# A change to a kernel

A Trainium2 kernel in raw Bass. Each change is traced through the code before it is run; then its result is given, and at the end why.

## The inputs

From the reference program:

~~~python
D_MODEL = 1024
BATCH = 1
SEQ = 512
DEPTH = 1
HEAD_DIM = 64
DIL_CONFIGS = ((128, 1), (512, 4), (2048, 16))
N_DIL_GROUPS = 3
DIL_HEADS = 4
DIL_WIDTH = DIL_HEADS * HEAD_DIM
MOBA_HEADS = 8
MOBA_WIDTH = MOBA_HEADS * HEAD_DIM
MOBA_BLOCK = 256
MOBA_TOPK = 3
MOBA_QCHUNK = 16
RMS_EPS = 1e-6
NEG_INF = -1e30
SPLIT_SIZES = (N_DIL_GROUPS * 3 * DIL_WIDTH, DIL_WIDTH, 3 * MOBA_WIDTH, MOBA_WIDTH, D_MODEL, D_MODEL)
IN_COLS = N_DIL_GROUPS * 3 * DIL_WIDTH + DIL_WIDTH + 4 * MOBA_WIDTH + 2 * D_MODEL
kernel_name = 'hybrid_dilated_moba_gated'
_drawn_inputs = setup_inputs
def setup_inputs(seed: int = 0) -> dict:
    key = jax.random.key(seed)
    ks = jax.random.split(key, 8)
    x = jax.random.normal(ks[0], (BATCH, SEQ, D_MODEL), jnp.float32)
    norm_g = 1.0 + 0.05 * jax.random.normal(ks[1], (DEPTH, D_MODEL), jnp.float32)
    w_in = jax.random.normal(ks[2], (DEPTH, D_MODEL, IN_COLS), jnp.float32) * D_MODEL ** -0.5
    b_merge = 0.1 * jax.random.normal(ks[3], (DEPTH, 2 * D_MODEL), jnp.float32)
    w_pa = jax.random.normal(ks[4], (DEPTH, DIL_WIDTH, D_MODEL), jnp.float32) * DIL_WIDTH ** -0.5
    w_pb = jax.random.normal(ks[5], (DEPTH, MOBA_WIDTH, D_MODEL), jnp.float32) * MOBA_WIDTH ** -0.5
    w_out = jax.random.normal(ks[6], (DEPTH, D_MODEL, D_MODEL), jnp.float32) * D_MODEL ** -0.5
    final_g = 1.0 + 0.05 * jax.random.normal(ks[7], (D_MODEL,), jnp.float32)
    return {'x': x, 'norm_g': norm_g, 'w_in': w_in, 'b_merge': b_merge,
            'w_pa': w_pa, 'w_pb': w_pb, 'w_out': w_out, 'final_g': final_g}
def setup_inputs(seed=0):
    import zlib
    import numpy as np
    out = dict(_drawn_inputs(seed))
    spreads = {}
    factors = {'norm_g': 3.942, 'b_merge': 8.0}
    for name, (base, spread) in spreads.items():
        noise = np.random.default_rng([zlib.crc32(name.encode()), seed]).standard_normal(out[name].shape)
        drawn = base * np.exp(spread * noise) if base else spread * noise
        out[name] = jnp.asarray(drawn.astype(out[name].dtype))
    for name, factor in factors.items():
        out[name] = (out[name] * factor).astype(out[name].dtype)
    return out
~~~

## The kernel

This version passes the check below. Parts that the changes do not touch are left out, as marked.

~~~python
from contextlib import ExitStack
import concourse.bass as bass
from concourse import mybir
import numpy as np
F32 = mybir.dt.float32
F32R = mybir.dt.float32r
I32 = mybir.dt.int32
ALU = mybir.AluOpType
ACT = mybir.ActivationFunctionType
AX = mybir.AxisListType
P = 128
SEQ = 512
D = 1024
TT = SEQ // P
KT_D = D // P
HD = 64
HU = 4
UW = HU * HD
EPS = 1e-6
BIG = 1e32
BAND, QUAD, HEX, FULL = range(4)
UNITS = [BAND, QUAD, HEX, FULL, FULL]
RESIDUE = (QUAD, HEX)
NU = len(UNITS)
NH = NU * HU
NDIL = 3
DIL = [1, 4, 16]
C_A = NDIL * 3 * UW
C_ZA = C_A
C_B = C_ZA + UW
C_ZB = C_B + 3 * 2 * UW
C_RA = C_ZB + 2 * UW
C_RB = C_RA + D
def slopes(n):
    return [float(np.float32(2.0 ** (-8.0 * (i + 1) / n))) for i in range(n)]
SLOPE = slopes(NDIL * HU) + slopes(2 * HU)
CHUNKS = []
# ... lines 38 to 44 left out
ND = D // P
for j in range(ND // 2):
    CHUNKS += [("ra", C_RA + 256 * j), ("rb", C_RB + 256 * j), ("y", 256 * j)]
NS = 2 * len(CHUNKS)
OUT_AT = len(CHUNKS) - 3
LOADS = [("w", c) for c in range(OUT_AT)] + [("out", 0), ("out", 1)] + \
        [("w", c) for c in range(OUT_AT, len(CHUNKS))] + [("out", 2), ("out", 3)]
NRAW = 3
FIRST_K = 4
HALVED = 2
WARM = 14
NRING = 4
SKEW = 8
APART = 64
RING = 2 * (2 * KT_D * P + APART)
LOAD_OF = {item: n for n, item in enumerate(LOADS)}
def step_kind(n):
    return CHUNKS[n // 2][0]
def unit_step(u, kind, j):
    return 2 * [c[0] for c in CHUNKS[:3 * (u + 1)]].index(kind, 3 * u) + j
def stacks_before(n):
    return 2 * sum(1 for m in range(n) if stacks(m))
def k_stacks_before(n):
    return 2 * sum(1 for m in range(n) if stacks(m) and step_kind(m) == "k")
def q_stacks_before(n):
    return 2 * sum(1 for m in range(n) if stacks(m) and step_kind(m) == "q")
def pbank(n):
    return n % 2
def stacks(n):
    return n < 6 * NU and step_kind(n) in "kq"
def last_user(n):
    return max([m for m in range(n) if m % 2 == n % 2 and step_kind(m) != "y"], default=None)
def in_residues(n):
    return n < 6 * NU and step_kind(n) == "v" and UNITS[n // 6] in (QUAD, HEX)
def residue_values_before(n):
    return sum(1 for m in range(n) if in_residues(m))
def taken_count(n):
    return sum(1 for m in range(n + 1)
               if m % 2 == n % 2 and step_kind(m) != "y" and not stacks(m) and not in_residues(m))
def ysteps(n):
    return sum(1 for m in range(n) if step_kind(m) == "y")
def fills(kind):
    if kind == FULL:
        return [(0, P * (i + 1), [(i, 0, 0, P * (i + 1))]) for i in range(TT)]
    if kind == BAND:
        return [(P, 512, [(0, P, 0, P), (1, 256, 0, 256)]),
                (0, 512, [(2, 0, P, 256), (3, 256, 2 * P, 256)])]
    return [(0, 256, [(i, 256 * (i % 2), P * i, P) for i in (2 * f, 2 * f + 1)]) for f in range(2)]
def prow(kind):
    if kind == FULL:
        return [(P * i * (i + 1) // 2, P * (i + 1)) for i in range(TT)]
    if kind == BAND:
        return [(P, P), (256, 256), (512, 256), (768, 256)]
    return [(P * i, P) for i in range(TT)]
def pfill(kind, f):
    if kind == FULL:
        return P * f * (f + 1) // 2
    return 256 * f if kind in RESIDUE else 512 * f
def blocks(kind):
    out = []
    for i, (at, n) in enumerate(prow(kind)):
        for b in range(n // P):
            kt = b if kind == FULL else (i - n // P + 1 + b if kind == BAND else i)
            out.append((i, kt, at + P * b))
    return sorted(out, key=lambda b: b[1]) if kind == FULL else out
T_KEYS = []
for _kt in range(TT):
    T_KEYS.append((sum(n for _, n in T_KEYS), max(SEQ - P * _kt, 256)))
T_ZERO = T_KEYS[-1][0]
T_FILL = 4 * P
T_WIDE = 3 * T_FILL
def minima(kind):
    if kind == FULL:
        return [(i, 1, i) for i in range(TT)]
    if kind == BAND:
        return [(0, 1, 0), (1, 1, 0), (2, 2, 1)]
    return [(0, TT, 1)]
GROUPS = [(i, 512 * e, 512) for i in range(TT) for e in range(2)]
GROUPS[-1:] = [(TT - 1, 512, 256), (TT - 1, 768, 256)]
def groups_of(i):
    return [g for g, (tile, _, _) in enumerate(GROUPS) if tile == i]
class Head:
    pass
HEADS = []
# ... lines 129 to 138 left out
TURN_BANK = []
# ... lines 140 to 143 left out
def bank_turns(b, fill):
    return TURN_BANK[:fill].count(b)
def scores_slot(h):
    return 6 * (h // HU + 1) + h % HU
SCORES = {scores_slot(h): h for h in range(NH)}
TURNS = {scores_slot(h) + 1: h for h in range(NH)}
VALUES = {scores_slot(h) + 2: h for h in range(NH)}
MISC = []
COEF = scores_slot(NDIL * HU - 1) + 2
COEF_END = COEF + 5
SCALED = [COEF + 6, COEF + 6, COEF + 7]
NTURN = 2
MISC += [(COEF + 7 + 2 * g + c, (c, g)) for g in range(NTURN) for c in range(2)]
LAST_MISC = scores_slot(NH - 1) + 2
GATED = [(LAST_MISC, "a", 0), (LAST_MISC, "b", 0), (LAST_MISC, "b", 1),
         (LAST_MISC + 1, "a", 1), (LAST_MISC + 1, "b", 2), (LAST_MISC + 1, "b", 3)]
def gated_in(slot):
    return [n for n, g in enumerate(GATED) if g[0] == slot]
def hybrid_layer_program(nc, x, norm_g, w_in, b_merge, w_pa, w_pb, w_out, final_g, out):
    stats_dram = nc.dram_tensor("stats_by_position", (SEQ, NDIL * 8), F32, kind="Internal").ap()
    top = ExitStack()
    with top:
        def sb(name, shape, dt, stack=top):
            return stack.enter_context(nc.sbuf_tensor(name, shape, dt))
        def sem(name):
            return top.enter_context(nc.semaphore(name))
# ... lines 170 to 181 left out
        d_hex = sb("d_hex", [P, P], F32)
        ident = sb("ident", [P, P], F32)
        vecs = sb("vecs", [24, P], F32)
        gb = sb("gb", [P, 24], F32)
        hbias = sb("hbias", [P, 16], F32)
        ss = sb("ss", [P, TT], F32)
        ss_part = sb("ss_part", [P, 2], F32)
        out_ss = sb("out_ss", [P, len(GROUPS)], F32)
        unread = sb("unread", [P, 1], F32)
        var = sb("var", [P, TT], F32)
        rvar = sb("rvar", [P, TT], F32)
        mean = sb("mean", [P, len(GROUPS)], F32)
        rms = sb("rms", [P, TT], F32)
        rstd = sb("rstd", [P, 2 * TT], F32)
        dstack = ExitStack()
        d_full = sb("d_full", [P, 512], F32, dstack)
        d_band = sb("d_band", [P, 512], F32, dstack)
        dstack.close()
        fg = sb("fg", [P, D], F32)
        hstack = ExitStack()
        hT_hi = sb("hT_hi", [P, KT_D, SEQ], F32R, hstack)
        hT_lo = sb("hT_lo", [P, KT_D, SEQ], F32R, hstack)
        xstack = ExitStack()
        xs = sb("xs", [P, TT, D], F32, xstack)
        squares = sb("squares", [P, TT, D], F32, xstack)
        xstack.close()
        astack = ExitStack()
        probs = sb("probs", [P, 2, 1280], F32, astack)
        KTs = sb("KTs", [P, HU, 2, SEQ], F32R, astack)
        QTs = sb("QTs", [P, HU, SEQ], F32R, astack)
        with ExitStack() as stack:
            V_even = sb("V_even", [P, TT, UW], F32, stack)
# ... lines 214 to 249 left out
        ps = top.enter_context(nc.psum_tensor("ps", [P, 8, 512], F32))
        def ybank(n):
            return SB if ysteps(n) % 2 == 0 else TB
        SB, TB, PVB, MB = 2, 4, 6, 7
        TURN_BANKS = [TB, TB + 1, MB]
        OUT_BANKS = [6, 7, 0, 1, 2, 3, 4, 5, 6]
        x_in = [sem(f"x_in{i}") for i in range(TT)]
        vec_in = sem("vec_in")
        fg_in = sem("fg_in")
        raw_in = [sem(f"raw_in{i}") for i in range(NRAW)]
        first_half_in = [sem(f"first_half_in{i}") for i in range(2)]
        const_step = sem("const_step")
        consts_ready = sem("consts_ready")
        squared = sem("squared")
        act_chain = sem("act_chain")
        dve_chain = sem("dve_chain")
        var_ready = sem("var_ready")
        rstd_ready = sem("rstd_ready")
        x_scaled = sem("x_scaled")
        x_scaled_low = sem("x_scaled_low")
        first_hi = sem("first_hi")
        first_lo = sem("first_lo")
        vecs_turned = sem("vecs_turned")
        gb_ready = sem("gb_ready")
        x_turned = sem("x_turned")
        hT_hi_ready = sem("hT_hi_ready")
# ... lines 276 to 327 left out
        w_in_t = w_in.rearrange("(k p) c -> p k c", p=P)
        w_pa_t = w_pa.rearrange("(k p) c -> p k c", p=P)
        w_pb_t = w_pb.rearrange("(k p) c -> p k c", p=P)
        w_out_t = w_out.rearrange("(k p) c -> p k c", p=P)
        x_t = x.rearrange("b (n p) d -> p (b n) d", p=P)
        out_t = out.rearrange("b (n p) d -> p (b n) d", p=P)
        def raw_waits(item, half=0):
            if item == ("w", 0):
                return first_half_in[half], 16
            n = LOAD_OF[item]
            count = 0
            for m in range(n % NRAW, n + 1, NRAW):
                k, c = LOADS[m]
                count += 0 if m == 0 else 32 if k == "w" and CHUNKS[c][0] == "y" else 16
            return raw_in[n % NRAW], count
        def halves_before(n):
            return (2 * sum(1 for k, _ in LOADS[:n + 1] if k == "w"),
                    2 * sum(1 for k, _ in LOADS[:n + 1] if k == "out"))
        def raw_half(n):
            slot = LOAD_OF[("w", n // 2)] % NRAW
            kt = 6 if step_kind(n) == "y" else KT_D
            return raw[:, slot, 0:kt * 256].rearrange("p (k c) -> p k c", k=kt)[:, :, P * (n % 2):P * (n % 2) + P], kt
        def ring_at(n):
            return KT_D * P * (n % NRING) + APART * (n % NRING // 2) + (SKEW if step_kind(n) == "v" else 0)
        def ring(t, n, kt):
            at = ring_at(n)
            return t[:, at:at + kt * P].rearrange("p (k c) -> p k c", k=kt)
        def raw_out(k):
            return raw[:, LOAD_OF[("out", k // 2)] % NRAW, D * (k % 2):D * (k % 2) + D]
        def wo(part, k):
            a, b = (wo_a_hi, wo_b_hi) if part == "hi" else (wo_a_lo, wo_b_lo)
            return a[:, k, :] if k < 5 else b[:, k - 5, :]
        def pair_ring(t, n):
            at = ring_at(n // 2 * 2)
            return t[:, at:at + 2 * KT_D * P].rearrange("p (j c) -> p j c", j=2)
        def residue_order(kind, t):
            return t if kind in (BAND, FULL) else t.rearrange("p (i r) -> p r i", r=TT)
        def residue_major(kind, t):
            return t if kind in (BAND, FULL) else t.rearrange("p (r i) -> p r i", r=TT)
        def nmin(h, i, n=1):
            if h.unit < NDIL:
                return stats[:, i:i + n, 8 * h.unit + h.local]
            return fmin[:, h.n - NDIL * HU, i:i + n]
        def row_sum(h, i):
            if h.unit < NDIL:
                return stats[:, i, 8 * h.unit + HU + h.local:8 * h.unit + HU + h.local + 1]
            return fsum[:, h.n - NDIL * HU, i:i + 1]
        def split_values(u):
            return V_split_odd if u % 2 else V_split_even
        def v_steps_before(n):
            return sum(1 for m in range(n) if step_kind(m) == "v" and UNITS[m // 6] == FULL)
        def turned_columns(t, f):
            t = t[:, T_FILL * f:T_FILL * f + T_FILL]
            return t if f < 2 else t.rearrange("p (a b c) -> p a b c", a=2, b=2)[:, :, 0, :]
        def halves(e):
            return slice(HD * e, HD * e + HD), slice(HD - HD * e, 2 * HD - HD * e)
        def before_in_place(n):
            last = HEADS[HU * (n // 6 - 1) + 2 * (n % 2) + 1]
            return last.s0 + len(last.fills)
        def turn_taken_wait(eng, fill):
            b = TURN_BANK[fill]
            eng.wait_ge(turn_taken[b], bank_turns(b, fill + 1))
        def proj_taken_wait(eng, n):
            if stacks(n) and step_kind(n) == "k":
                eng.wait_ge(k_low, k_stacks_before(n) + 2)
            elif stacks(n):
                eng.wait_ge(stacked, q_stacks_before(n) + 2)
            elif in_residues(n):
                eng.wait_ge(v_rows_ready, residue_values_before(n) + 1)
            else:
                eng.wait_ge(proj_taken[pbank(n)], taken_count(n))
        block = top.enter_context(nc.Block())
        @block.sync
        def _(sp):
            for i in range(TT):
                sp.dma_start(xs[:, i, :], x_t[:, i, :]).then_inc(x_in[i], 16)
            def place_values(u):
                V = V_odd if u % 2 else V_even
                sp.wait_ge(v_rows_ready, 2 * u)
                sp.wait_ge(valued, HU * (u - 1))
                for t in range(TT):
                    sp.dma_start(V[32 * t:32 * t + 32, :, :],
                                 V_rows[:, t, :]).then_inc(v_placed, 16)
            def copy_keys(n):
                j = n % 2
                for e in range(2):
                    same, other = halves(e)
                    sp.wait_ge(k_low, k_stacks_before(n) + e + 1)
                    heads = KTs[:, 2 * j + e, :, :].bitcast(F32)
                    sp.dma_start(heads[other, :, :], heads[same, :, :]).then_inc(k_copied[j], 16)
            for n, (k, c) in enumerate(LOADS):
                for m in range(6 * NU):
# ... lines 420 to 424 left out
                if n == NRAW:
                    sp.wait_ge(first_lo, 1)
                if n >= NRAW:
                    ring_n, out_n = halves_before(n - NRAW)
                    sp.wait_ge(hi_ready, ring_n)
                    sp.wait_ge(lo_ready, ring_n)
                    if out_n:
                        sp.wait_ge(wo_hi_ready, out_n)
                        sp.wait_ge(wo_lo_ready, out_n)
                slot, s = raw[:, n % NRAW, :], raw_in[n % NRAW]
                if k == "out":
                    sp.dma_start(slot.rearrange("p (k c) -> p k c", k=2), w_out_t[:, 2 * c:2 * c + 2, :]).then_inc(s, 16)
                elif CHUNKS[c][0] == "y":
                    at = CHUNKS[c][1]
                    dst = slot[:, 0:6 * 256].rearrange("p (k c) -> p k c", k=6)
                    sp.dma_start(dst[:, 0:2, :], w_pa_t[:, :, at:at + 256]).then_inc(s, 16)
                    sp.dma_start(dst[:, 2:6, :], w_pb_t[:, :, at:at + 256]).then_inc(s, 16)
                else:
                    at = CHUNKS[c][1]
                    dst = slot.rearrange("p (k c) -> p k c", k=KT_D)
                    if n == 0:
                        sp.dma_start(dst[:, :, 0:P], w_in_t[:, :, at:at + P]).then_inc(first_half_in[0], 16)
                        sp.dma_start(dst[:, :, P:256], w_in_t[:, :, at + P:at + 256]).then_inc(first_half_in[1], 16)
                    else:
                        sp.dma_start(dst, w_in_t[:, :, at:at + 256]).then_inc(s, 16)
            sp.wait_ge(masked, _s)
            sp.dma_start(fg[:, :], final_g.partition_broadcast(P)).then_inc(fg_in, 16)
            sp.wait_ge(projected, NS - 2)
            for i in range(2):
                sp.dma_start(res[:, i, :], x_t[:, i, :]).then_inc(res_in[i], 16)
            for i in range(TT):
                for e, g in ((0, groups_of(i)[0]), (1, groups_of(i)[-1])):
                    half = slice(512 * e, 512 * e + 512)
                    sp.wait_ge(out_done, g + 1)
                    sp.dma_start(out_t[:, i, half], weighted[:, i % 2, half]).then_inc(stored[i % 2], 16)
                if i + 2 < TT:
                    sp.wait_ge(res_squared, groups_of(i)[-1] + 1)
                    sp.wait_ge(weighed, groups_of(i)[-1] + 1)
                    sp.dma_start(res[:, i % 2, :], x_t[:, i + 2, :]).then_inc(res_in[i % 2], 16)
            for b in range(2):
                sp.wait_ge(stored[b], 16 * TT)
        @block.gpsimd
        def _(pool):
            steps = [0]
            def link(ins):
                ins.then_inc(const_step, 1)
                steps[0] += 1
                pool.wait_ge(const_step, steps[0])
            link(nc.gpsimd.memset(ident[:], 0.0))
            nc.gpsimd.affine_select(out=ident[:], in_=ident[:], compare_op=ALU.not_equal, fill=1.0, base=0,
                                    pattern=[[-1, P]], channel_multiplier=1).then_inc(consts_ready, 1)
            pool.wait_ge(consts_ready, 1)
            def lows(n):
                pool.wait_ge(hi_ready, n + 1)
                s, count = raw_waits(("w", n // 2), n % 2)
                pool.wait_ge(s, count)
                if n >= NRING:
                    pool.wait_ge(projected, n - 2)
                src, kt = raw_half(n)
                nc.gpsimd.tensor_tensor(ring(w_lo, n, kt), src, ring(w_hi, n, kt).bitcast(F32),
                                        ALU.subtract).then_inc(lo_ready, 1)
# ... lines 486 to 498 left out
            link(nc.gpsimd.affine_select(out=d_quad[:], in_=d_quad[:], compare_op=ALU.is_ge, fill=BIG, base=0,
                                         pattern=[[-1, P]], channel_multiplier=1))
            nc.gpsimd.iota(d_hex[:].bitcast(I32), [[-1, P]], base=0, channel_multiplier=1).then_inc(consts_ready, 1)
            pool.wait_ge(consts_ready, 2)
            src, kt = raw_half(0)
            hi, lo = ring(w_hi, 0, kt), ring(w_lo, 0, kt)
            low_k, high_k = slice(0, FIRST_K), slice(FIRST_K, KT_D)
            pool.wait_ge(first_half_in[0], 16)
            nc.gpsimd.tensor_copy(hi[:, low_k, :], src[:, low_k, :]).then_inc(first_hi, 1)
            nc.gpsimd.tensor_copy(hi[:, high_k, :], src[:, high_k, :]).then_inc(hi_ready, 1)
            pool.wait_ge(hi_ready, 1)
            nc.gpsimd.tensor_tensor(lo[:, high_k, :], src[:, high_k, :], hi[:, high_k, :].bitcast(F32),
                                    ALU.subtract).then_inc(lo_ready, 1)
            pool.wait_ge(first_half_in[1], 16)
            src, kt = raw_half(1)
            nc.gpsimd.tensor_copy(ring(w_hi, 1, kt), src).then_inc(hi_ready, 1)
            def normalise(h):
                pool.wait_ge(frec_ready, h.n - NDIL * HU + 1)
                for i, (at, n) in enumerate(h.rows):
                    row = probs[:, h.n % 2, at:at + n]
                    nc.gpsimd.tensor_tensor(row, row, frec[:, h.n - NDIL * HU, i:i + 1].broadcast_to([P, n]),
                                            ALU.mult).then_inc(normed, 1)
            def scale_group(g):
                pool.wait_ge(values_taken, HU * (g + 1))
                pool.wait_ge(coef_ready, NDIL)
                o = o_dil[:, g, :, :].rearrange("p t (h c) -> p (t h) c", c=HD)
                c = coef[:, TT * g:TT * g + TT, :].rearrange("p t h -> p (t h)")
                nc.gpsimd.tensor_tensor(o, o, c.unsqueeze(2).broadcast_to([P, TT * HU, HD]),
                                        ALU.mult).then_inc(o_scaled, 1)
            def add_residue_groups():
                quad, hexa = (o_dil[:, g, :, :].rearrange("p t c -> p (t c)") for g in (QUAD, HEX))
                pool.wait_ge(o_scaled, NDIL)
                nc.gpsimd.tensor_tensor(quad, quad, hexa, ALU.add).then_inc(o_scaled, 1)
            for n in range(1, NS):
                if n - 2 in TURNS and HEADS[TURNS[n - 2]].kind == FULL:
# ... lines 534 to 539 left out
                    add_residue_groups()
        @block.tensor
        def _(pe):
            pe.wait_ge(consts_ready, 1)
            for _ in range(WARM):
                pe.matmul(ps[:, 0, 0:P], ident[:, :], ident[:, :], start=True, stop=True)
            for i in range(TT):
                if i < HALVED:
                    pe.wait_ge(x_scaled, i + 1)
                else:
                    pe.wait_ge(x_scaled_low, i - HALVED + 1)
                for k in range(KT_D):
                    if i >= HALVED and k == KT_D // 2:
                        pe.wait_ge(x_scaled, i + 1)
                    if i == 1 and k == 7:
                        pe.wait_ge(gb_ready, 1)
                    last = pe.transpose(ps[:, k, P * i:P * i + P], xs[:, i, P * k:P * k + P], ident[:, :])
                    if i == TT - 1:
                        last.then_inc(x_turned, 1)
                if i == 0:
                    pe.wait_ge(vec_in, 32)
                    pe.transpose(ps[:, 7, SEQ - 24:SEQ], vecs[:, :], ident[0:24, 0:24]).then_inc(vecs_turned, 1)
            def weights_wait(n):
                pe.wait_ge(hi_ready, n + 1)
                pe.wait_ge(lo_ready, n + 1)
            def term(out, k, kts, wh, wl, hh, hl, hh_count=0):
                if hh_count:
                    pe.wait_ge(hT_hi_ready, hh_count)
                pe.matmul(out, wh, hh, start=(k == 0), stop=False)
                pe.matmul(out, wl, hh, start=False, stop=False)
                if hh_count:
                    pe.wait_ge(hT_lo_ready, hh_count)
                return pe.matmul(out, wh, hl, start=False, stop=(k == kts - 1))
            def step_pieces(n):
# ... lines 574 to 593 left out
                def column_tile(k):
                    if n == 1 and k == 0:
                        pe.wait_ge(hT_lo_ready, 2)
                    if n == 0 and k == 0:
                        pe.wait_ge(hT_lo_ready, 1)
                    if n == 0 and k == FIRST_K:
                        weights_wait(0)
                    last = term(ps[:, pbank(n), :], k, KT_D, ring(w_hi, n, KT_D)[:, k, :],
                                ring(w_lo, n, KT_D)[:, k, :], hT_hi[:, k, :], hT_lo[:, k, :],
                                hh_count=k + 1 if n == 0 else 0)
                    if k == KT_D - 1:
                        last.then_inc(projected, 1)
                def value_rows(i, ks):
                    t = 2 * (n % 2) + i
                    for k in ks:
                        hh, hl = (h[:, k, P * t:P * t + P] for h in (hT_hi, hT_lo))
                        wh, wl = (pair_ring(w, n)[:, :, P * k:P * k + P] for w in (w_hi, w_lo))
                        o = ps[:, pbank(n), UW * i:UW * i + UW].rearrange("p (j c) -> p j c", j=2)
                        pe.matmul(o, hh, wh, start=(k == 0), stop=False)
                        pe.matmul(o, hl, wh, start=False, stop=False)
                        last = pe.matmul(o, hh, wl, start=False, stop=(k == KT_D - 1))
                    if i == 1 and ks[-1] == KT_D - 1:
                        last.then_inc(projected, 1)
                def branches(ks):
                    for k in ks:
                        b = k >= 2
                        last = term(ps[:, ybank(n) + b, :], k - 2 * b, 4 if b else 2, ring(w_hi, n, 6)[:, k, :],
                                    ring(w_lo, n, 6)[:, k, :], gat_hi[:, k, :], gat_lo[:, k, :])
                    if ks[-1] == 5:
                        last.then_inc(projected, 1)
# ... lines 624 to 633 left out
            def turn_misc(m, c, g):
                if m:
                    pe.wait_ge(misc_taken, m)
                if third_begun[0]:
                    pe.wait_ge(turn_taken[2], third_begun[0])
                misc_begun[0] += 1
                pe.wait_ge(o_scaled, 1 if g == BAND else NDIL + 1)
                for t in range(TT):
                    last = pe.transpose(ps[:, MB, P * t:P * t + P], o_dil[:, g, t, P * c:P * c + P], ident[:, :])
                last.then_inc(misc_ready, 1)
# ... lines 644 to 679 left out
            def values(h):
# ... lines 681 to 698 left out
                V = V_odd if h.unit % 2 else V_even
# ... lines 700 to 758 left out
        def _(act):
            def highs(n):
                s, count = raw_waits(("w", n // 2), n % 2)
                act.wait_ge(s, count)
                if n == 2:
                    act.wait_ge(hi_ready, 2)
                if n >= NRING:
                    act.wait_ge(projected, n - 2)
                src, kt = raw_half(n)
                nc.scalar.copy(ring(w_hi, n, kt), src).then_inc(hi_ready, 1)
            def wo_highs(k):
                s, count = raw_waits(("out", k // 2))
                act.wait_ge(s, count)
                if k == 0:
                    act.wait_ge(gated_lo, 6)
                    act.wait_ge(gated_hi, 6)
                if k == 5:
                    act.wait_ge(projected, NS - 2)
                nc.scalar.copy(wo("hi", k), raw_out(k)).then_inc(wo_hi_ready, 1)
            act.dma_start(vecs[0:8, :], norm_g.rearrange("l (k p) -> (l k) p", p=P)).then_inc(vec_in, 16)
            act.dma_start(vecs[8:24, :], b_merge.rearrange("l (k p) -> (l k) p", p=P)).then_inc(vec_in, 16)
            act.wait_ge(consts_ready, 1)
            nc.scalar.activation(unread[:], ident[:, 0:1], ACT.Sqrt)
            def square_rows(i, n):
                act.wait_ge(x_in[i], 16)
                nc.scalar.activation(squares[:, i, 0:n], xs[:, i, 0:n], ACT.Square,
                                     accum_out=ss[:, i:i + 1]).then_inc(squared, 1)
            def root(i):
                act.wait_ge(var_ready, i + 1)
                nc.scalar.activation(rstd[:, i:i + 1], rvar[:, i:i + 1], ACT.Sqrt).then_inc(rstd_ready, 1)
            def scale_low_half(i):
                act.wait_ge(rstd_ready, i + 1)
                half = xs[:, i, 0:D // 2]
                nc.scalar.activation(half, half, ACT.Copy, scale=rstd[:, i:i + 1]).then_inc(x_scaled_low, 1)
            for i in range(HALVED):
                square_rows(i, D)
                root(i)
            square_rows(2, D)
            square_rows(3, D // 2)
            for i in range(HALVED, TT):
                root(i)
            for i in range(HALVED, TT):
                scale_low_half(i)
            act.wait_ge(gb_ready, 1)
            for k in range(KT_D):
                act.wait_ge(x_turned, k + 1)
                nc.scalar.activation(hT_hi[:, k, :], ps[:, k, :], ACT.Copy,
                                     scale=gb[:, k:k + 1]).then_inc(hT_hi_ready, 1)
            def take_step(n):
                kind = step_kind(n)
                u, j = n // 6, n % 2
                src = ps[:, pbank(n), :]
                if kind in ("k", "q", "v"):
# ... lines 812 to 814 left out
                    if kind in "kq":
                        for e in range(2):
                            same, _ = halves(e)
                            dst = KTs[same, 2 * j + e, 0, :] if kind == "k" else QTs[same, 2 * j + e, :]
                            nc.scalar.activation(residue_major(UNITS[u], dst), residue_order(UNITS[u], src[same, :]),
                                                 ACT.Copy,
                                                 scale=HD ** -0.5 if kind == "q" else 1.0).then_inc(split_hi, 1)
                    else:
                        if UNITS[u] == FULL:
# ... lines 824 to 826 left out
                        elif UNITS[u] == BAND:
                            V = V_odd if u % 2 else V_even
# ... lines 829 to 834 left out
                elif kind == "z":
                    act.wait_ge(projected, n + 1)
                    nc.scalar.activation(zf[:, n - NZ0, :], src, ACT.Tanh, scale=0.5).then_inc(z_tanh, 1)
                elif kind in ("ra", "rb"):
                    act.wait_ge(projected, n + 1)
# ... lines 840 to 845 left out
                    nc.scalar.activation(gate[:, 2 * b + j, :], src, ACT.Tanh, scale=0.5,
                                         bias=hbias[:, 8 * b + c:8 * b + c + 1]).then_inc(proj_taken[pbank(n)], 1)
            def take_turns(h):
                for f in range(h.tfills):
                    if h.kind == FULL:
# ... lines 851 to 854 left out
                        if f == 2:
                            src = src.rearrange("p (a c) -> p a c", a=2)
                        nc.scalar.copy(dst, src).then_inc(turned_hi, 1)
                    elif (h.t0 + f) % 2 == 0:
                        act.wait_ge(turned, h.t0 + f + 1)
# ... lines 860 to 864 left out
            def exps(h, between):
                for i, (at, n) in enumerate(h.rows):
                    k = [a <= i < a + c for a, c, _ in h.minima].index(True)
                    act.wait_ge(min_ready, h.m0 + k + 1)
                    row = probs[:, h.n % 2, at:at + n]
                    nc.scalar.activation(row, row, ACT.Exp, bias=nmin(h, i), scale=-1.0,
                                         accum_out=row_sum(h, i)).then_inc(exp_ready, 1)
                    if i == 1:
                        between()
            def take_o_lows(h):
                act.wait_ge(valued, h.n + 1)
                if h.n > NDIL * HU:
                    act.wait_ge(values_taken, h.n)
                nc.scalar.copy(o_lows[:, :], ps[HD:2 * HD, PVB, :]).then_inc(o_lows_ready, 1)
            def by_position(g):
                return stats_dram.rearrange("(n p) c -> p n c" if DIL[g] == 1 else "(p n) c -> p n c", p=P)
            def store_stats(g):
                act.wait_ge(exp_ready, TT * HU * (g + 1))
                cols = slice(8 * g, 8 * g + 8)
                act.dma_start(by_position(g)[:, :, cols], stats[:, :, cols]).then_inc(stats_out, 16)
            def load_stats():
                act.wait_ge(stats_out, 16 * NDIL)
                for g in range(NDIL):
                    dst = stats3[:, TT * g:TT * g + TT, :, :].rearrange("p n g c -> p n (g c)")
                    act.dma_start(dst, by_position(g)).then_inc(stats_in, 16)
            def merged_high(n):
                d = ysteps(n)
                act.wait_ge(merged, d + 1)
                nc.scalar.copy(mrg_hi[:, d, :], ysum[:, d % 2, :]).then_inc(mrg_hi_ready, 1)
# ... lines 894 to 932 left out
            for i in range(TT):
                for g in groups_of(i):
                    _, at, n = GROUPS[g]
                    act.wait_ge(res_added, g + 1)
                    nc.scalar.activation(ps[:, OUT_BANKS[g], 0:n], res[:, i % 2, at:at + n],
                                         ACT.Square, accum_out=out_ss[:, g:g + 1]).then_inc(res_squared, 1)
                act.wait_ge(out_mean, groups_of(i)[-1] - i)
                act.wait_ge(res_squared, groups_of(i)[-1] + 1)
                nc.scalar.activation(rms[:, i:i + 1], out_ss[:, g:g + 1], ACT.Sqrt, scale=1.0 / D,
                                     bias=mean[:, g - 1:g]).then_inc(out_rms, 1)
        @block.vector
        def _(dve):
            chain = [0]
            def link(ins):
                ins.then_inc(dve_chain, 1)
                chain[0] += 1
                dve.wait_ge(dve_chain, chain[0])
            def scale_rows(i, at):
                dve.wait_ge(rstd_ready, i + 1)
                nc.vector.tensor_scalar(xs[:, i, at:], xs[:, i, at:], rstd[:, i:i + 1], None,
                                        ALU.mult).then_inc(x_scaled, 1)
            def variance(i):
                dve.wait_ge(squared, i + 1)
                link(nc.vector.tensor_scalar(var[:, i:i + 1], ss[:, i:i + 1], 1.0 / D, EPS, ALU.mult, ALU.add))
                nc.vector.reciprocal(rvar[:, i:i + 1], var[:, i:i + 1]).then_inc(var_ready, 1)
            def turn_vectors():
                dve.wait_ge(vecs_turned, 1)
                link(nc.vector.tensor_copy(gb[:], ps[:, 7, SEQ - 24:SEQ]))
                nc.vector.tensor_scalar(hbias[:], gb[:, 8:24], 0.5, None, ALU.mult).then_inc(gb_ready, 1)
            for i in range(HALVED):
                variance(i)
                scale_rows(i, 0)
            turn_vectors()
            last, high = TT - 1, slice(D // 2, D)
            dve.wait_ge(x_in[last], 16)
            link(nc.vector.scalar_tensor_tensor(out=squares[:, last, high], in0=xs[:, last, high], scalar=1.0,
                                                in1=xs[:, last, high], op0=ALU.mult, op1=ALU.mult,
                                                accum_out=ss_part[:, 0:1]))
            nc.vector.tensor_scalar(ss_part[:, 1:2], ss_part[:, 0:1], 1.0 / D, EPS, ALU.mult,
                                    ALU.add).then_inc(dve_chain, 1)
            chain[0] += 1
            variance(last - 1)
            dve.wait_ge(dve_chain, chain[0])
            dve.wait_ge(squared, last + 1)
            link(nc.vector.scalar_tensor_tensor(out=var[:, last:TT], in0=ss[:, last:TT], scalar=1.0 / D,
                                                in1=ss_part[:, 1:2], op0=ALU.mult, op1=ALU.add))
            nc.vector.reciprocal(rvar[:, last:TT], var[:, last:TT]).then_inc(var_ready, 1)
            for i in range(HALVED, TT):
                scale_rows(i, D // 2)
            dve.wait_ge(first_hi, 1)
            src, kt = raw_half(0)
            nc.vector.tensor_tensor(ring(w_lo, 0, kt)[:, 0:FIRST_K, :], src[:, 0:FIRST_K, :],
                                    ring(w_hi, 0, kt)[:, 0:FIRST_K, :].bitcast(F32),
                                    ALU.subtract).then_inc(first_lo, 1)
            for k in range(KT_D):
# ... lines 988 to 991 left out
            def wo_lows(k):
                dve.wait_ge(wo_hi_ready, k + 1)
                nc.vector.tensor_tensor(wo("lo", k), raw_out(k), wo("hi", k).bitcast(F32),
                                        ALU.subtract).then_inc(wo_lo_ready, 1)
# ... lines 996 to 1009 left out
            def take_step(n):
# ... lines 1011 to 1018 left out
                elif kind == "z":
                    z = zf[:, n - NZ0, :]
                    dve.wait_ge(z_tanh, n - NZ0 + 1)
                    nc.vector.scalar_tensor_tensor(out=z, in0=z, scalar=1.0, in1=ps[:, pbank(n), :],
                                                   op0=ALU.add, op1=ALU.mult).then_inc(proj_taken[pbank(n)], 1)
            def take_misc(m, c, g):
                dve.wait_ge(misc_ready, m + 1)
                src, acc = ps[:, MB, :], dil_T[:, c, :]
                if g == 0:
                    nc.vector.tensor_copy(acc, src).then_inc(misc_taken, 1)
                else:
                    dve.wait_ge(misc_taken, m)
                    acc = residue_order(g, acc)
                    nc.vector.tensor_tensor(acc, residue_major(g, src), acc, ALU.add).then_inc(misc_taken, 1)
            def gate_dilated(c):
                m = [at for _, at in MISC].index((c, NTURN - 1))
                dve.wait_ge(misc_taken, m + 1)
                proj_taken_wait(dve, NZ0 + c)
                nc.vector.tensor_tensor(zf[:, c, :], dil_T[:, c, :], zf[:, c, :], ALU.mult).then_inc(dil_gated, 1)
            def gate_moba(c):
                dve.wait_ge(values_taken, NDIL * HU + 2 * c + 2)
                proj_taken_wait(dve, NZ0 + 2 + c)
                z = zf[:, 2 + c, :]
                nc.vector.tensor_tensor(z, o_full[:, c, :], z, ALU.mult).then_inc(moba_gated, 1)
            def recips(h):
                n = h.n - NDIL * HU
                dve.wait_ge(exp_ready, TT * (h.n + 1))
                nc.vector.reciprocal(frec[:, n, :], fsum[:, n, :]).then_inc(frec_ready, 1)
            def gated_lows(n):
                _, w, c = GATED[n]
                t = c if w == "a" else 2 + c
                dve.wait_ge(gated_hi, n + 1)
                nc.vector.tensor_tensor(gat_lo[:, t, :], zf[:, t, :], gat_hi[:, t, :].bitcast(F32),
                                        ALU.subtract).then_inc(gated_lo, 1)
# ... lines 1053 to 1093 left out
            def min_rows(h, k):
                i, n, f = h.minima[k]
                dve.wait_ge(masked, h.s0 + f + 1)
                at, w = h.rows[i]
                src = probs[:, h.n % 2, at:at + n * w].rearrange("p (i c) -> p i c", i=n)
                nc.vector.tensor_reduce(nmin(h, i, n), src, AX.X, ALU.min).then_inc(min_ready, 1)
            def softmax_in(h, between):
                k = 0
                for f in range(len(h.fills)):
                    mask_fill(h, f)
                    if f == min(1, len(h.fills) - 1):
                        between()
                    while k < len(h.minima) and h.minima[k][2] < f:
                        min_rows(h, k)
                        k += 1
                while k < len(h.minima):
                    min_rows(h, k)
                    k += 1
            def take_values(h):
                if h.unit < NDIL:
                    dve.wait_ge(valued, h.n + 1)
                    nc.vector.tensor_copy(o_dil[:, h.unit, :, HD * h.local:HD * h.local + HD],
                                          ps[:, PVB, 0:UW].rearrange("p (t c) -> p t c", t=TT)
                                          ).then_inc(values_taken, 1)
                else:
                    dve.wait_ge(o_lows_ready, h.n - NDIL * HU + 1)
                    dst = o_full[h.part:h.part + HD, (h.n - NDIL * HU) // 2, :]
                    nc.vector.tensor_tensor(dst, ps[0:HD, PVB, :], o_lows[:, :], ALU.add).then_inc(values_taken, 1)
            def coef_begin():
                dve.wait_ge(stats_in, 16 * NDIL)
                m = [stats3[:, :, g, 0:HU] for g in range(NDIL)]
                link(nc.vector.tensor_tensor(gmin[:], m[0], m[1], ALU.min))
                link(nc.vector.tensor_tensor(gmin[:], gmin[:], m[2], ALU.min))
                nc.vector.tensor_tensor(gdif[:], gmin[:].unsqueeze(2).broadcast_to([P, NDIL * TT, NDIL, HU]),
                                        stats3[:, :, :, 0:HU], ALU.subtract).then_inc(gdif_ready, 1)
            def coef_end():
                dve.wait_ge(gexp_ready, 1)
                link(nc.vector.tensor_tensor(gsum[:], gexp[:], stats3[:, :, :, HU:2 * HU], ALU.mult))
                link(nc.vector.tensor_tensor(gtot[:], gsum[:, :, 0, :], gsum[:, :, 1, :], ALU.add))
                link(nc.vector.tensor_tensor(gtot[:], gtot[:], gsum[:, :, 2, :], ALU.add))
                link(nc.vector.reciprocal(grec[:], gtot[:]))
                for g in range(NDIL):
                    r = slice(TT * g, TT * g + TT)
                    nc.vector.tensor_tensor(coef[:, r, :], gexp[:, r, g, :], grec[:, r, :],
                                            ALU.mult).then_inc(coef_ready, 1)
# ... lines 1139 to 1230 left out
_INS = ["x", "norm_g", "w_in", "b_merge", "w_pa", "w_pb", "w_out", "final_g"]
_FLAT = {"w_in", "w_pa", "w_pb", "w_out"}
def kernel(**inputs):
# ... lines 1234 to 1237 left out
    for name in _INS:
# ... lines 1239 to 1242 left out
        args.append(nc.dram_tensor(f"in_{name}", a.shape, mybir.dt.from_np(a.dtype), kind="ExternalInput").ap())
    out = nc.dram_tensor("out_0", (1, SEQ, D), F32, kind="ExternalOutput").ap()
# ... lines 1245 to 1248 left out
~~~

## The check

Each version is built for the chip and then run in the instruction-level simulator with its race detector on. The run must end, and the outputs must be finite and agree with the reference within bounds. A version can fail by a data race, a semaphore race, a deadlock, NaN or inf, wrong values, a read of memory that it has not written, or a refusal by the build. The simulator fills memory that was never written with NaN and refuses most reads of bytes that still belong to an earlier tile.

## Change 1, to the kernel above

~~~diff
--- before.py
+++ after.py
@@ -51,7 +51,6 @@
         [("w", c) for c in range(OUT_AT, len(CHUNKS))] + [("out", 2), ("out", 3)]
 NRAW = 3
 FIRST_K = 4
-HALVED = 2
 WARM = 14
 NRING = 4
 SKEW = 8
@@ -185,11 +184,11 @@
         gb = sb("gb", [P, 24], F32)
         hbias = sb("hbias", [P, 16], F32)
         ss = sb("ss", [P, TT], F32)
-        ss_part = sb("ss_part", [P, 2], F32)
+        ss_part = sb("ss_part", [P, TT], F32)
+        ss_mean = sb("ss_mean", [P, TT], F32)
         out_ss = sb("out_ss", [P, len(GROUPS)], F32)
         unread = sb("unread", [P, 1], F32)
         var = sb("var", [P, TT], F32)
-        rvar = sb("rvar", [P, TT], F32)
         mean = sb("mean", [P, len(GROUPS)], F32)
         rms = sb("rms", [P, TT], F32)
         rstd = sb("rstd", [P, 2 * TT], F32)
@@ -204,6 +203,7 @@
         xstack = ExitStack()
         xs = sb("xs", [P, TT, D], F32, xstack)
         squares = sb("squares", [P, TT, D], F32, xstack)
+        diag = sb("diag", [P, TT, P], F32, xstack)
         xstack.close()
         astack = ExitStack()
         probs = sb("probs", [P, 2, 1280], F32, astack)
@@ -257,16 +257,15 @@
         vec_in = sem("vec_in")
         fg_in = sem("fg_in")
         raw_in = [sem(f"raw_in{i}") for i in range(NRAW)]
-        first_half_in = [sem(f"first_half_in{i}") for i in range(2)]
+        first_in = [sem(f"first_in{i}") for i in range(3)]
         const_step = sem("const_step")
         consts_ready = sem("consts_ready")
         squared = sem("squared")
         act_chain = sem("act_chain")
         dve_chain = sem("dve_chain")
-        var_ready = sem("var_ready")
-        rstd_ready = sem("rstd_ready")
-        x_scaled = sem("x_scaled")
-        x_scaled_low = sem("x_scaled_low")
+        part_ready = sem("part_ready")
+        rms_ready = sem("rms_ready")
+        diag_ready = sem("diag_ready")
         first_hi = sem("first_hi")
         first_lo = sem("first_lo")
         vecs_turned = sem("vecs_turned")
@@ -332,8 +331,6 @@
         x_t = x.rearrange("b (n p) d -> p (b n) d", p=P)
         out_t = out.rearrange("b (n p) d -> p (b n) d", p=P)
         def raw_waits(item, half=0):
-            if item == ("w", 0):
-                return first_half_in[half], 16
             n = LOAD_OF[item]
             count = 0
             for m in range(n % NRAW, n + 1, NRAW):
@@ -443,8 +440,9 @@
                     at = CHUNKS[c][1]
                     dst = slot.rearrange("p (k c) -> p k c", k=KT_D)
                     if n == 0:
-                        sp.dma_start(dst[:, :, 0:P], w_in_t[:, :, at:at + P]).then_inc(first_half_in[0], 16)
-                        sp.dma_start(dst[:, :, P:256], w_in_t[:, :, at + P:at + 256]).then_inc(first_half_in[1], 16)
+                        for m, ks in enumerate((slice(0, FIRST_K), slice(FIRST_K, KT_D))):
+                            sp.dma_start(dst[:, ks, 0:P], w_in_t[:, ks, at:at + P]).then_inc(first_in[m], 16)
+                        sp.dma_start(dst[:, :, P:256], w_in_t[:, :, at + P:at + 256]).then_inc(first_in[2], 16)
                     else:
                         sp.dma_start(dst, w_in_t[:, :, at:at + 256]).then_inc(s, 16)
             sp.wait_ge(masked, _s)
@@ -503,13 +501,14 @@
             src, kt = raw_half(0)
             hi, lo = ring(w_hi, 0, kt), ring(w_lo, 0, kt)
             low_k, high_k = slice(0, FIRST_K), slice(FIRST_K, KT_D)
-            pool.wait_ge(first_half_in[0], 16)
+            pool.wait_ge(first_in[0], 16)
             nc.gpsimd.tensor_copy(hi[:, low_k, :], src[:, low_k, :]).then_inc(first_hi, 1)
+            pool.wait_ge(first_in[1], 16)
             nc.gpsimd.tensor_copy(hi[:, high_k, :], src[:, high_k, :]).then_inc(hi_ready, 1)
             pool.wait_ge(hi_ready, 1)
             nc.gpsimd.tensor_tensor(lo[:, high_k, :], src[:, high_k, :], hi[:, high_k, :].bitcast(F32),
                                     ALU.subtract).then_inc(lo_ready, 1)
-            pool.wait_ge(first_half_in[1], 16)
+            pool.wait_ge(first_in[2], 16)
             src, kt = raw_half(1)
             nc.gpsimd.tensor_copy(ring(w_hi, 1, kt), src).then_inc(hi_ready, 1)
             def normalise(h):
@@ -543,22 +542,17 @@
             pe.wait_ge(consts_ready, 1)
             for _ in range(WARM):
                 pe.matmul(ps[:, 0, 0:P], ident[:, :], ident[:, :], start=True, stop=True)
+            pe.wait_ge(vec_in, 32)
+            pe.transpose(ps[:, 7, SEQ - 24:SEQ], vecs[:, :], ident[0:24, 0:24]).then_inc(vecs_turned, 1)
             for i in range(TT):
-                if i < HALVED:
-                    pe.wait_ge(x_scaled, i + 1)
-                else:
-                    pe.wait_ge(x_scaled_low, i - HALVED + 1)
+                pe.wait_ge(diag_ready, i + 1)
                 for k in range(KT_D):
-                    if i >= HALVED and k == KT_D // 2:
-                        pe.wait_ge(x_scaled, i + 1)
-                    if i == 1 and k == 7:
+                    if i == 0 and k == KT_D - 1:
                         pe.wait_ge(gb_ready, 1)
-                    last = pe.transpose(ps[:, k, P * i:P * i + P], xs[:, i, P * k:P * k + P], ident[:, :])
+                    last = pe.matmul(ps[:, k, P * i:P * i + P], xs[:, i, P * k:P * k + P], diag[:, i, :],
+                                     start=True, stop=True)
                     if i == TT - 1:
                         last.then_inc(x_turned, 1)
-                if i == 0:
-                    pe.wait_ge(vec_in, 32)
-                    pe.transpose(ps[:, 7, SEQ - 24:SEQ], vecs[:, :], ident[0:24, 0:24]).then_inc(vecs_turned, 1)
             def weights_wait(n):
                 pe.wait_ge(hi_ready, n + 1)
                 pe.wait_ge(lo_ready, n + 1)
@@ -779,26 +773,15 @@
             act.dma_start(vecs[8:24, :], b_merge.rearrange("l (k p) -> (l k) p", p=P)).then_inc(vec_in, 16)
             act.wait_ge(consts_ready, 1)
             nc.scalar.activation(unread[:], ident[:, 0:1], ACT.Sqrt)
-            def square_rows(i, n):
+            for i in range(TT):
+                low = slice(0, D // 2)
                 act.wait_ge(x_in[i], 16)
-                nc.scalar.activation(squares[:, i, 0:n], xs[:, i, 0:n], ACT.Square,
+                nc.scalar.activation(squares[:, i, low], xs[:, i, low], ACT.Square,
                                      accum_out=ss[:, i:i + 1]).then_inc(squared, 1)
-            def root(i):
-                act.wait_ge(var_ready, i + 1)
-                nc.scalar.activation(rstd[:, i:i + 1], rvar[:, i:i + 1], ACT.Sqrt).then_inc(rstd_ready, 1)
-            def scale_low_half(i):
-                act.wait_ge(rstd_ready, i + 1)
-                half = xs[:, i, 0:D // 2]
-                nc.scalar.activation(half, half, ACT.Copy, scale=rstd[:, i:i + 1]).then_inc(x_scaled_low, 1)
-            for i in range(HALVED):
-                square_rows(i, D)
-                root(i)
-            square_rows(2, D)
-            square_rows(3, D // 2)
-            for i in range(HALVED, TT):
-                root(i)
-            for i in range(HALVED, TT):
-                scale_low_half(i)
+                act.wait_ge(squared, i + 1)
+                act.wait_ge(part_ready, i + 1)
+                nc.scalar.activation(var[:, i:i + 1], ss[:, i:i + 1], ACT.Sqrt, scale=1.0 / D,
+                                     bias=ss_mean[:, i:i + 1]).then_inc(rms_ready, 1)
             act.wait_ge(gb_ready, 1)
             for k in range(KT_D):
                 act.wait_ge(x_turned, k + 1)
@@ -947,38 +930,27 @@
                 ins.then_inc(dve_chain, 1)
                 chain[0] += 1
                 dve.wait_ge(dve_chain, chain[0])
-            def scale_rows(i, at):
-                dve.wait_ge(rstd_ready, i + 1)
-                nc.vector.tensor_scalar(xs[:, i, at:], xs[:, i, at:], rstd[:, i:i + 1], None,
-                                        ALU.mult).then_inc(x_scaled, 1)
-            def variance(i):
-                dve.wait_ge(squared, i + 1)
-                link(nc.vector.tensor_scalar(var[:, i:i + 1], ss[:, i:i + 1], 1.0 / D, EPS, ALU.mult, ALU.add))
-                nc.vector.reciprocal(rvar[:, i:i + 1], var[:, i:i + 1]).then_inc(var_ready, 1)
-            def turn_vectors():
-                dve.wait_ge(vecs_turned, 1)
-                link(nc.vector.tensor_copy(gb[:], ps[:, 7, SEQ - 24:SEQ]))
-                nc.vector.tensor_scalar(hbias[:], gb[:, 8:24], 0.5, None, ALU.mult).then_inc(gb_ready, 1)
-            for i in range(HALVED):
-                variance(i)
-                scale_rows(i, 0)
-            turn_vectors()
-            last, high = TT - 1, slice(D // 2, D)
-            dve.wait_ge(x_in[last], 16)
-            link(nc.vector.scalar_tensor_tensor(out=squares[:, last, high], in0=xs[:, last, high], scalar=1.0,
-                                                in1=xs[:, last, high], op0=ALU.mult, op1=ALU.mult,
-                                                accum_out=ss_part[:, 0:1]))
-            nc.vector.tensor_scalar(ss_part[:, 1:2], ss_part[:, 0:1], 1.0 / D, EPS, ALU.mult,
-                                    ALU.add).then_inc(dve_chain, 1)
-            chain[0] += 1
-            variance(last - 1)
-            dve.wait_ge(dve_chain, chain[0])
-            dve.wait_ge(squared, last + 1)
-            link(nc.vector.scalar_tensor_tensor(out=var[:, last:TT], in0=ss[:, last:TT], scalar=1.0 / D,
-                                                in1=ss_part[:, 1:2], op0=ALU.mult, op1=ALU.add))
-            nc.vector.reciprocal(rvar[:, last:TT], var[:, last:TT]).then_inc(var_ready, 1)
-            for i in range(HALVED, TT):
-                scale_rows(i, D // 2)
+            def square_rows(i):
+                high = slice(D // 2, D)
+                dve.wait_ge(x_in[i], 16)
+                link(nc.vector.scalar_tensor_tensor(out=squares[:, i, high], in0=xs[:, i, high], scalar=1.0,
+                                                    in1=xs[:, i, high], op0=ALU.mult, op1=ALU.mult,
+                                                    accum_out=ss_part[:, i:i + 1]))
+                nc.vector.tensor_scalar(ss_mean[:, i:i + 1], ss_part[:, i:i + 1], 1.0 / D, EPS, ALU.mult,
+                                        ALU.add).then_inc(part_ready, 1)
+            def root_diagonal(i):
+                dve.wait_ge(rms_ready, i + 1)
+                link(nc.vector.reciprocal(rstd[:, i:i + 1], var[:, i:i + 1]))
+                nc.vector.tensor_scalar(diag[:, i, :], ident[:, :], rstd[:, i:i + 1], None,
+                                        ALU.mult).then_inc(diag_ready, 1)
+            dve.wait_ge(consts_ready, 1)
+            for i in range(TT):
+                square_rows(i)
+                root_diagonal(i)
+                if i == 0:
+                    dve.wait_ge(vecs_turned, 1)
+                    link(nc.vector.tensor_copy(gb[:], ps[:, 7, SEQ - 24:SEQ]))
+                    nc.vector.tensor_scalar(hbias[:], gb[:, 8:24], 0.5, None, ALU.mult).then_inc(gb_ready, 1)
             dve.wait_ge(first_hi, 1)
             src, kt = raw_half(0)
             nc.vector.tensor_tensor(ring(w_lo, 0, kt)[:, 0:FIRST_K, :], src[:, 0:FIRST_K, :],
~~~

### Trace

1. Hunks in order.
- `HALVED` goes.
- `ss_part` becomes `[P, TT]`, `ss_mean` `[P, TT]` is new, `rvar` goes.
- `diag` `[P, TT, P]` F32 joins `xstack` after `squares`.
- `first_half_in` (2) becomes `first_in` (3). `var_ready`, `rstd_ready`, `x_scaled`, `x_scaled_low` go, and `part_ready`, `rms_ready`, `diag_ready` come.
- `raw_waits` loses its `("w", 0)` case.
- Sync cuts the first half-chunk load into two k ranges. GpSimd waits on each.
- PE turns `vecs` first, then multiplies `xs` by `diag` where it transposed scaled `xs`.
- ACT squares low halves and takes the root. DVE squares high halves, inverts and builds `diag`.

2. Space. `diag` takes 4*128*4 = 2048 bytes. `xstack` was 16 + 16 = 32 KiB and is now 34 KiB. `astack` begins at the same base with `probs` 10 KiB, `KTs` 16 KiB, `QTs` 8 KiB, which is 34 KiB before `V_even`, so the peak is not set by `xstack`. `ss_part` grows by 8 bytes, and `ss_mean` replaces the 16 bytes of `rvar`. Summed by tensor size, growth outside `xstack` is 8 bytes; the total cannot be formed from the printed lines. Semaphores: six removed, six added.

3. Overlay of `diag`. Its bytes are 32 to 34 KiB from the base. `QTs` begins at 26 KiB with 2 KiB per head, so `diag` lies exactly under `QTs[:, 3, :]`. Can that be written while PE still reads `diag`? The printed writer is ACT's `take_step` for "q". ACT has by then passed `act.wait_ge(x_turned, k + 1)` up to 8. `x_turned` rises on the matmuls with i = 3, and matmuls complete in program order per the Trainium skill's TensorE page, so all 32 reads of `diag` and `xs` are over. DVE's writes to `diag` come before them through `diag_ready`. `stack_parts` is not printed; its QTs writes need a projected step, which follows these matmuls on PE.

4. Overlay of `squares`. DVE now writes all high halves, ACT the low halves. Are those ordered with later ACT and DVE writes of `KTs` and `QTs`? Each DVE square goes through `link`, then `diag_ready`, PE, `x_turned`, ACT. Each ACT square is followed by `act.wait_ge(squared, i + 1)` and `rms_ready`, on which DVE waits. Both directions are ordered. The two halves 0:512 and 512:1024 are disjoint.

5. ACT loop, i = 0. `x_in[0]` reaches 16; Square gives `ss[:, 0]` and `squared` = 1; ACT waits for it, so the accumulator is not read stale. It then waits `part_ready` 1. DVE wrote `ss_part[:, 0]` through `link`, then `ss_mean[:, 0] = part/1024 + EPS`, incrementing on that instruction. Sqrt computes sqrt(ss/1024 + ss_mean), the full mean square plus EPS. i = 2 waits `squared` 3, `part_ready` 3; i = 3 waits 4 and 4. The scale is a float and the bias a `[P, 1]` SBUF operand, both legal in an ACTIVATE.

6. DVE loop. `rms_ready` i + 1, then `link(reciprocal)` into `rstd[:, i]`, then `diag[:, i, :] = ident * rstd`. The scalar was written one instruction earlier; the Vector page warns that such a read is stale without a semaphore, and `link` supplies the wait. `ident` is guarded by `dve.wait_ge(consts_ready, 1)`: the first increment is on the `affine_select` that finishes it, and the second is GpSimd's later iota. The removed `dve.wait_ge(squared, ...)` waits guarded reads of `ss` that DVE no longer makes.

7. Arithmetic of the matmul. `lhsT = xs[:, i, P*k:...]` has tokens on partitions and features as columns; `rhs = diag[:, i, :]`. out[f, t] = sum over p of xs[p, f] * diag[p, t] = xs[t, f] * rstd[t]. That is the scaled transpose, shape [128, 128]. Off-diagonal terms are zero times finite loaded x, so no NaN arises. Both operands are F32 in SBUF, the same kind as the warm-up matmuls on `ident`. Rounding stays near fp32; with SEQ 512 and blocks of 256 there are only two blocks against a top-k of 3, so small differences cannot flip a selection.

8. Does PE see loaded `xs`? PE waits only `diag_ready`, but DVE passed `x_in[i]` before its squares, so the load is ordered ahead of `diag_ready` i + 1. Nothing writes `xs` in place any more, so ACT and DVE reads beside PE reads are harmless.

9. PSUM. The `vecs` transpose writes bank 7 columns 488:512 after `vec_in` 32. DVE reads them after `vecs_turned`. Does PE write bank 7 during that read? The first such matmul is i = 0, k = 7, preceded by `gb_ready`, which comes after the linked copy. For i = 1, 2, 3 bank 7 has no other user until ACT reads it on `x_turned` 8. Each matmul has `start=True` with nothing accumulating across columns, so cleared bits hurt nobody. ACT on bank k runs while PE is at k + 1 or later.

10. A cycle? DVE: squares 0, needs `rms_ready` 1 from ACT, which needs `part_ready` 1 already given. `diag_ready` 1 follows, then DVE waits `vecs_turned`, which PE gives before its first `diag_ready` wait. PE stops at k = 7 for `gb_ready`, which DVE gives next. For i = 1 to 3 ACT and DVE alternate with no PE dependence. `vec_in` comes from DMAs ACT issues before any wait. No cycle.

11. First weights. The two DMAs fill k 0:4 and 4:8 of columns 0:128, the third columns 128:256. GpSimd copies low k after `first_in[0]`, high k after `first_in[1]`, half 1 after `first_in[2]`. Each semaphore receives one DMA and is waited at 16. DVE's low subtraction sits behind `first_hi`. The slot is reloaded at n = 3 after `first_lo` 1, `hi_ready` 2, `lo_ready` 2, which cover all three landings.

12. `raw_waits(("w", 0), 1)`, reached from `lows(1)`. Now n = 0 and m = 0 adds 0, so the result is `raw_in[0]`, 0: a wait that is always met. Is the data still ordered? `lows(1)` runs on GpSimd after its own `pool.wait_ge(first_in[2], 16)` and after `hi_ready` 2, so yes. A wait of zero is odd, yet satisfiable by the initial value and independent of increments. `highs(2)` uses item ("w", 1): n = 1, count 16, unchanged. Load 3 counts 0 + 16 = 16 as before.

13. `gb` and `hbias`: ACT still waits `gb_ready` 1 before its scaled copies, and DVE linked the `gb` copy. No remaining printed line names `rvar`, `HALVED` or the removed semaphores; unprinted lines are not judged.

14. Weighing. No fault was found. The riskiest access is `diag` under `QTs` head 3, closed by `act.wait_ge(x_turned, k + 1)`; next is PE's bank 7 write, closed by the `gb_ready` wait at i = 0. The zero-valued wait leaves a small residue of doubt. The forecast is that this version passes.

Verdict before the run: it passes the check (chance of passing: 87 in 100).

### Result

The version passed the check. It also gave the right result on a Trainium2 chip.

## Why change 1 passed

A near version failed with a data race:

~~~text
PsumBankConflict: PSUM bank conflict (core 0): DVE READ(ps) and the earlier PE WRITE(ps) both use PSUM bank 7, partitions 0-31, and nothing orders them: the earlier instruction is PE instruction #31 and engine DVE is only synchronized with PE instructions through #23.
Prior Instruction I-608 :  PE Matmult out=[dt.float32@ps_set+3712:[[4096, 128], [1, 128]]] in=[dt.float32@diag_set+128:[[512, 128], [1, 128]], dt.float32@xs_set+1920:[[4096, 128], [1, 128]]] start_tensor_calc=True stop_tensor_calc=True tile_size=(128, 128) tile_position=(0, 0) 
[cut]
~~~

From that version to this one (the hunks that bear on the fault; 3 others are left out):

~~~diff
--- before.py
+++ after.py
@@ -542,8 +543,10 @@
             for _ in range(WARM):
                 pe.matmul(ps[:, 0, 0:P], ident[:, :], ident[:, :], start=True, stop=True)
+            pe.wait_ge(vec_in, 32)
+            pe.transpose(ps[:, 7, SEQ - 24:SEQ], vecs[:, :], ident[0:24, 0:24]).then_inc(vecs_turned, 1)
             for i in range(TT):
                 pe.wait_ge(diag_ready, i + 1)
                 for k in range(KT_D):
-                    if i == TT - 1 and k == KT_D - 1:
+                    if i == 0 and k == KT_D - 1:
                         pe.wait_ge(gb_ready, 1)
                     last = pe.matmul(ps[:, k, P * i:P * i + P], xs[:, i, P * k:P * k + P], diag[:, i, :],
@@ -551,7 +554,4 @@
                     if i == TT - 1:
                         last.then_inc(x_turned, 1)
-                if i == 0:
-                    pe.wait_ge(vec_in, 32)
-                    pe.transpose(ps[:, 7, SEQ - 24:SEQ], vecs[:, :], ident[0:24, 0:24]).then_inc(vecs_turned, 1)
             def weights_wait(n):
                 pe.wait_ge(hi_ready, n + 1)
@@ -948,5 +948,5 @@
                 square_rows(i)
                 root_diagonal(i)
-                if i == 1:
+                if i == 0:
                     dve.wait_ge(vecs_turned, 1)
                     link(nc.vector.tensor_copy(gb[:], ps[:, 7, SEQ - 24:SEQ]))
~~~

The easiest place to break is PSUM bank 7. The `vecs` transpose writes columns 488:512 there, DVE copies them into `gb`, and every k = 7 matmul writes the same bank.

In the near version the transpose came after the i = 0 matmuls, DVE read at `if i == 1:` after building the second diagonal, and PE waited for `gb_ready` only at i = 3, k = 7. Diagonal 1 had already freed PE.

The message names exactly that pair: `ps_set+3712` is 7*512 + 128 and `diag_set+128` is i = 1, so the write is i = 1, k = 7. With 14 warm-ups and eight i = 0 matmuls, #23 is the transpose and #31 is this matmul. DVE's read was ordered only behind #23. Different columns do not help: the Trainium skill's PSUM page sets the hazard by bank and quadrant.

Here `if i == 0 and k == KT_D - 1:` with `pe.wait_ge(gb_ready, 1)` stands before the first matmul into bank 7. `gb_ready` follows the linked copy, so all four k = 7 writes come after the read. That early gate also needs the transpose ahead of it; left behind it, PE would wait on DVE, and DVE on `vecs_turned` (not run). Moving the copy to i = 0 lets PE resume sooner.

The trace in hindsight. The forecast was right. Step 9 decided it: it asked whether PE writes bank 7 during the `gb` read and closed that with the `gb_ready` wait at i = 0, k = 7. Step 10 showed that the early gate makes no cycle.

Step 3 left `stack_parts` open and step 13 the unprinted uses of removed names. Step 12 assumed that `lows(1)` is called in GpSimd's partly left-out loop. The pass settles for the simulator the doubt about the zero-valued wait and the overlay of `diag` on `QTs`. The correct chip run agrees with both but proves no ordering.

To carry over. When a small transpose shares a PSUM bank with a loop of matmuls, check that the reader's completion gates the first matmul into that bank after the transpose, not a later one, and that the transpose is issued before that gate.
